# A change to a kernel

A Trainium2 kernel in Tile. Each change is traced through the code before it is run; then its result is given, and at the end why.

## The inputs

From the reference program:

~~~python
D_MODEL = 1024
BATCH = 1
SEQ = 256
DEPTH = 2
GRID_W = 64
CTX_LEN = 256
EPS = 1e-6
N_DIR = 2
D_CONV = D_MODEL // 4
D_MLSTM = D_MODEL // 2
D_LRU = D_MODEL // 4
D_MIX = D_CONV + D_MLSTM + D_LRU
CONV_WIDTH = 31
MLSTM_HEADS = 4
MLSTM_HD = D_MLSTM // MLSTM_HEADS
MLSTM_CHUNK = 128
LRU_HEADS = 4
LRU_BW = D_LRU // LRU_HEADS
LRU_CONV_WIDTH = 4
LRU_C = 8.0
SPLITS = (D_CONV, D_CONV, D_MLSTM, D_MLSTM, D_MLSTM, D_MLSTM,
          N_DIR * MLSTM_HEADS, N_DIR * MLSTM_HEADS, D_LRU, D_LRU)
IN_COLS = sum(SPLITS)
N_GROUPS = 4
EXPERTS_PER_GROUP = 4
N_EXPERTS = N_GROUPS * EXPERTS_PER_GROUP
TOP_K = 2
D_EXPERT = 512
kernel_name = 'hybrid_conv_mlstm_rglru_hmoe_dit'
~~~

The reference program's inputs, by name, type and shape:

~~~text
x: float32 [1, 256, 1024]
c: float32 [1, 1024]
ctx: float32 [1, 256, 1024]
c_ctx: float32 [1024]
w_mod: float32 [2, 1024, 6144]
b_mod: float32 [2, 6144]
norm1_g: float32 [2, 1024]
norm2_g: float32 [2, 1024]
w_in: float32 [2, 1024, 3088]
conv_w: float32 [2, 31, 256]
conv_b: float32 [2, 256]
conv_ln_g: float32 [2, 256]
conv_ln_b: float32 [2, 256]
mlstm_b_i: float32 [2, 2, 4]
mlstm_b_f: float32 [2, 2, 4]
mlstm_norm_g: float32 [2, 512]
lru_conv_w: float32 [2, 2, 4, 256]
lru_conv_b: float32 [2, 2, 256]
lru_w_a: float32 [2, 2, 4, 64, 64]
lru_b_a: float32 [2, 2, 256]
lru_w_x: float32 [2, 2, 4, 64, 64]
lru_b_x: float32 [2, 2, 256]
lru_lambda: float32 [2, 2, 256]
w_out: float32 [2, 1024, 1024]
w_rg: float32 [2, 1024, 4]
b_rg: float32 [2, 4]
w_re: float32 [2, 1024, 16]
b_re: float32 [2, 16]
w_gate: float32 [2, 16, 1024, 512]
w_up: float32 [2, 16, 1024, 512]
w_down: float32 [2, 16, 512, 1024]
final_g: float32 [1024]
~~~

## The kernel

This version passes the check below. Parts that the changes do not touch are left out, as marked.

~~~python
from contextlib import ExitStack
import concourse.bass as bass
import concourse.tile as tile
from concourse import mybir
from concourse._compat import with_exitstack
F32 = mybir.dt.float32
F32R = mybir.dt.float32r
I32 = mybir.dt.int32
AF = mybir.ActivationFunctionType
OP = mybir.AluOpType
AX = mybir.AxisListType
P = 128
D = 1024
KC = 8
NE = 16
# ... lines 16 to 19 left out
C_IDENT, C_MB0, C_MB1, C_TRI0, C_TRI1, C_STRICT, C_IOTA = [128 * i for i in range(7)]
C_MISC = 128 * 7
NCONST = C_MISC + 32
RING = 7
# ... lines 24 to 30 stand in the diff
@with_exitstack
def hybrid_kernel(ctx, tc, x, c, cx, c_ctx, w_mod, b_mod, norm1_g, norm2_g, w_in, conv_w, conv_b, conv_ln_g,
                  conv_ln_b, mlstm_b_i, mlstm_b_f, mlstm_norm_g, lru_conv_w, lru_conv_b, lru_w_a, lru_b_a,
                  lru_w_x, lru_b_x, lru_lambda, w_out, w_rg, b_rg, w_re, b_re, w_gate, w_up, w_down, final_g,
                  consts, out, dbg=None):
    nc = tc.nc
    V, S, G, T = nc.vector, nc.scalar, nc.gpsimd, nc.tensor
    keep = ctx.enter_context(tc.tile_pool(name="keep", bufs=1))
    ring = ctx.enter_context(tc.tile_pool(name="ring", bufs=RING))
    dram = ctx.enter_context(tc.tile_pool(name="dram", bufs=1, space=bass.MemoryType.DRAM))
    box = {}
    def show(name, ap):
        if dbg is not None and name in dbg:
            nc.sync.dma_start(dbg[name], ap)
    Yd = dram.tile([NE - NPE, P, D], F32, name="Yd", tag="Yd")
    cnt = [0]
    def bank(shape=(P, 512)):
        cnt[0] += 1
        return box["ps"].tile(list(shape), F32, tag="ps", name=f"ps{cnt[0]}", bufs=box["nps"])
    def kt(shape, dt=F32, name=None, tag=None, bufs=1):
        return keep.tile(list(shape), dt, name=name, tag=tag or name, bufs=bufs)
    blob = kt([P, NCONST], name="blob")
# ... lines 53 to 60 left out
    mhalf = kt([P, 4], name="mhalf")
# ... lines 62 to 65 left out
    def hload(a, name, tag, pool=None):
        t = (pool or keep).tile([P, 2, D], F32, name=name, tag=tag, bufs=1)
        nc.sync.dma_start(t, halves(a))
        return t
# ... lines 70 to 99 left out
    def columns(gi):
        rt, o = rts[gi]
        pc = kt([P, o], name=f"pc{gi}")
        ps = bank()
        T.transpose(ps[:, :o], rt[:o, :], ident[:o, :o])
        V.tensor_copy(pc, ps[:, :o])
        for name, _ in groups[gi]:
            _, o0, n = col[name]
# ... lines 108 to 148 left out
    wn = [0]
    def wtile(src, shape, pool=None):
# ... lines 151 to 166 left out
        for hf in range(2):
# ... lines 168 to 176 left out
    def mod_mm(l, q, tmp, ws=None):
        ps = bank()
        for hf in range(2):
# ... lines 180 to 184 left out
        mp = tmp.tile([P, 512], F32, tag="t2", name=f"mp{l}_{q}")
# ... lines 186 to 197 left out
    def mod_scale(dst, l, ch, g, a=0, b=KC):
# ... lines 199 to 201 left out
    def gate_rows(l, ch, pool, tag, ms, bufs=1):
        g = {}
        for m in ms:
            t = pool.tile([P, D], F32, tag=tag, name=f"gr{l}_{ch}_{m}", bufs=bufs)
            for hf in range(2):
                ps = bank()
                for f in range(4):
                    k = 8 * ch + 4 * hf + f
                    T.transpose(ps[:, f * P:f * P + P], modc[l][:, k, m:m + 1].to_broadcast([P, P]), ident)
                S.copy(t[:, hf * 512:hf * 512 + 512], ps)
            g[m] = t
        return g
# ... lines 214 to 227 left out
        ps = bank([P, 2, 2, P])
# ... lines 229 to 233 left out
    def norm_ev(ps, kp, m, l, sc, ch, dst, lo, c0, perm, tmp, tag="t2", eng=None, both=None):
# ... lines 235 to 258 left out
        else:
            both.append(([lambda kk=kk: put((S, V)[m], d, kk) for kk in range(2)],
# ... lines 261 to 269 left out
    def thin0(ps, w, srcs, n, ks, last=True, first=True):
        for si, src in enumerate(srcs):
            for k in ks:
                j = k % 4
                T.matmul(ps[32 * j:32 * j + 32, :n], w[:, k, :], src[k // 4][:, k % 4, :n],
                         start=(first and si == 0 and k < 4), stop=(last and si == len(srcs) - 1 and k >= 4))
    def thin1(w, srcs, nt, tmp, name, ps=None):
        n = nt * P
        if ps is None:
            ps = bank()
            thin0(ps, w, srcs, n, range(KC))
        sb = tmp.tile([P, 512], F32, tag="t2", name=f"{name}s")
# ... lines 282 to 288 left out
    def mixer(l, hs, fill):
        last = l == 1
        nseq = 1 if last else 2
        NO = 256 * nseq
        nto = 2 * nseq
        with tc.tile_pool(name=f"mx{l}", bufs=1, reuse_waits="tile") as mx, \
                tc.tile_pool(name=f"mp{l}", bufs=1, space=bass.MemoryType.PSUM, reuse_waits="tile") as mps:
            box["ps"], box["nps"] = mps, 8
            NB = {"t2": 4, "t4": 4, "q4": 6, "sm": 4}
# ... lines 298 to 306 stand in the diff
                return tmp.tile(shape, F32, "t2", f"{name}{l}")
            def sm(name, shape, dt=F32, tag=None):
                return mx.tile(list(shape), dt, name=f"{name}{l}", tag=tag or name)
            def pump(n=1):
                for _ in range(n):
                    late = box.pop("late", None)
                    if fill:
                        box["late"] = fill.pop(0)(tmp)
                    if late:
                        late()
            ngh = sm("ngh", [P, 512])
            def ld_ngh():
                nc.sync.dma_start(ngh, mlstm_norm_g[l].partition_broadcast(P))
            def half_ngh():
                V.tensor_scalar(ngh, ngh, 0.5, None, op0=OP.mult)
            def thin_w():
                w = sm("w16", [P, KC, 32])
# ... lines 324 to 326 left out
            if l == 0:
                mn = tc.manual_schedule(engines=START)
                mn.__enter__()
                box["rows"] = sm("rows", [P, 5, P], tag="D")
                load_rows(0, nc.scalar)
                load_rows(1, nc.scalar)
                for gi in (2, 3, 4):
                    load_rows(gi, nc.gpsimd)
# ... lines 335 to 341 stand in the diff
                    t = t if t is not None else ring.tile([P, KC, 256], F32, tag="w", name="wx")
                    nc.sync.dma_start(t[:, 4 * hf:4 * hf + 4], w_in[l, 512 * hf:512 * hf + 512, 2576:2832]
                                      .rearrange("(k p) f -> p k f", p=P))
                    return t
                wx = [kpart(None, 0)] + [sm("wx" + p, [P, KC, 256], F32R, tag=t) for p, t in (("h", "mixOl"), ("l", "C"))]
# ... lines 347 to 358 left out
                def into(m):
                    h = xin[m]
                    x2 = [t4(f"xs{m}{i}", [P, D]) for i in range(2)]
                    xs.append(norm_nat([h[:, i, :] for i in range(2)], x2, rstd_of(h, sm(f"ss{m}", [P, 3, 2]), x2)))
# ... lines 363 to 366 left out
                def ev(kps):
                    both = []
                    for kp in kps:
                        for m in range(2):
                            norm_ev(pss[kp, m], kp, m, l, s1, 0, uh, ul, 256 * m, False, tmp, "q4", (V, G)[m], both)
                    for hi, _, _ in both:
                        for f in hi:
                            f()
                    for _, un, _ in both:
                        for f in un:
                            f()
                    for _, _, lo in both:
# ... lines 379 to 512 left out
            def gates4():
                AT = t2("AT", (64, 4, P))
# ... lines 515 to 518 left out
                MT = t2("MT", (64, 4, P))
                G.memset(MT, 0.0)
                for n in range(4):
                    for d in range(2):
                        pr = slice(32 * d, 32 * d + 4)
                        i = orders[d][n]
                        a, o = AT[pr, i, :], MT[pr, i, :]
                        if d == 1:
                            a, o = a[:, ::-1], o[:, ::-1]
                        V.tensor_tensor_scan(o, a, a, mp[pr, n:n + 1], op0=OP.max, op1=OP.max)
                        e = P - 1 if d == 0 else 0
                        V.tensor_tensor(mp[pr, n + 1:n + 2], MT[pr, i, e:e + 1], LT[pr, i:i + 1], op=OP.add)
                gt["MT"] = MT
            def gates5():
                pmn = bank([P, 4, 64])
                for i in range(4):
                    T.transpose(pmn[:, i, :], gt["MT"][:, i, :], ident[:64, :64])
                for d in range(2):
                    V.tensor_copy(Mn[:, :, 4 * d:4 * d + 4], pmn[:, :, 32 * d:32 * d + 4])
                V.tensor_tensor(emt, Mn, Bn, op=OP.add)
                S.activation(emt, emt, AF.Exp, scale=-1.0)
            lr = {}
            def lru_taps(ch):
                lr[ch] = xc, th, aa, ti = [q4(f"lr{j}{ch}", [P, 2, 512]) for j in range(4)]
                for d in range(2):
                    ix = (l * 2 + d) * 2 + ch
                    xo = xc[:, d, :].rearrange("p (s t) -> p s t", s=2)
                    for j in range(4):
                        jj = ((l * 2 + d) * 4 + j) * 2 + ch
                        wcol = col["lcw"][:, jj:jj + 1]
                        s0 = j if d == 0 else 6 - j
                        src = xp[:, ch, :, s0:s0 + 256]
                        if j == 0:
                            V.tensor_scalar(xo, src, wcol, col["lcb"][:, ix:ix + 1], op0=OP.mult, op1=OP.add)
                        else:
                            V.scalar_tensor_tensor(xo, src, wcol, xo, op0=OP.mult, op1=OP.add)
            def lru_scan(ch):
                xc, th, aa, ti = lr[ch]
                for d in range(2):
                    ix = (l * 2 + d) * 2 + ch
                    for wi, (dst, bn) in enumerate(((th, "ba"), (ti, "bx"))):
                        ps = bank()
                        T.matmul(ps, bd[:, wi, d, ch, :], xc[:, d, :], start=True, stop=True)
                        S.activation(dst[:, d, :], ps, AF.Tanh, scale=0.5, bias=halfs[bn][:, ix:ix + 1])
                    S.activation(aa[:, d, :], th[:, d, :], AF.Exp, scale=scol[:, ix:ix + 1], bias=scol[:, ix:ix + 1])
                    S.activation(th[:, d, :], th[:, d, :], AF.Tanh, scale=snh[:, ix:ix + 1], bias=snh[:, ix:ix + 1])
                S.activation(th, th, AF.Sqrt)
                V.scalar_tensor_tensor(ti, ti, 1.0, xc, op0=OP.add, op1=OP.mult)
                V.scalar_tensor_tensor(th, aa, 1.0, th, op0=OP.add, op1=OP.mult)
                V.scalar_tensor_tensor(th, th, 0.5, ti, op0=OP.mult, op1=OP.mult)
                lo, cxs = slice(0, 256), slice(256, 512)
                V.tensor_tensor_scan(xc[:, 0, cxs], aa[:, 0, cxs], th[:, 0, cxs], 0.0, op0=OP.mult, op1=OP.add)
                V.tensor_tensor_scan(xc[:, 0, lo], aa[:, 0, lo], th[:, 0, lo], xc[:, 0, 511:512],
                                     op0=OP.mult, op1=OP.add)
                V.tensor_tensor_scan(xc[:, 1, cxs][:, ::-1], aa[:, 1, cxs][:, ::-1], th[:, 1, cxs][:, ::-1], 0.0,
                                     op0=OP.mult, op1=OP.add)
                V.tensor_tensor_scan(xc[:, 1, lo][:, ::-1], aa[:, 1, lo][:, ::-1], th[:, 1, lo][:, ::-1],
                                     xc[:, 1, 256:257], op0=OP.mult, op1=OP.add)
                V.tensor_tensor(rh[:, ch, :], xc[:, 0, :NO], xc[:, 1, :NO], op=OP.add)
            cb = t4("cb", [P, 2, nseq, 286])
            G.memset(cb[:, :, :, 0:15], 0.0)
            G.memset(cb[:, :, :, 271:286], 0.0)
            acc = t4("acc", [P, 2, nseq, 256])
            xp = t4("xp", [P, 2, 2, 262])
            G.memset(xp[:, :, :, 0:3], 0.0)
            G.memset(xp[:, :, :, 259:262], 0.0)
            rh = t4("rh", [P, 2, NO])
            if last:
# ... lines 587 to 593 stand in the diff
                    ps = zps[ch] or zT(wx, ch * P, 512)
                    S.copy(xp[:, ch, :, 3:259], ps.rearrange("p (s t) -> p s t", s=2))
                    if last or ch == 0:
                        (gates2, gates3)[ch]()
                    lru_taps(ch)
            def z_conv(wv, wg, between):
                for ch in range(2):
                    pg = zT(wg, ch * P, NO)
                    tg = t2(f"tg{ch}")
                    S.activation(tg[:, :NO], pg[:, :NO], AF.Tanh, scale=0.5)
                    between[2 * ch]()
                    pv = zT(wv, ch * P, NO)
                    V.scalar_tensor_tensor(cb[:, ch, :, 15:271], tg[:, :NO].rearrange("p (s t) -> p s t", t=256), 1.0,
                                           pv[:, :NO].rearrange("p (s t) -> p s t", t=256), op0=OP.add, op1=OP.mult)
# ... lines 608 to 619 left out
            if last:
                z_conv(w0[0], w0[1], (none,) * 4)
                z_x(wsplit(w_in[l], 2576))
                z_qk(512, qT, NO, DH ** -0.5, chain)
            else:
# ... lines 625 to 627 left out
                z_qk(512, qT, NO, DH ** -0.5, (chain[4], none, none, none))
            z_qk(1024, kT, 512, 1.0, (none,) * 4)
            for ch in range(2):
                for j in range(NTAP):
                    wcol = cwh[:, (l * NTAP + j) * 2 + ch:(l * NTAP + j) * 2 + ch + 1]
                    src = cb[:, ch, :, j:j + 256]
# ... lines 634 to 701 left out
            def chunk_b(n):
                for d in range(2):
# ... lines 704 to 730 left out
                    if outp:
# ... lines 732 to 734 left out
                        for hd in range(4):
                            src = nums[hd // 2][:, hd % 2, 0:P]
# ... lines 737 to 768 left out
            xnat = t4("xnat", [P, nto, 256])
            bst = sm("bst", [P, 4, 6])
            bag = sm("bag", [P, 4, 4])
            def ln_in():
                for i in range(nto):
# ... lines 774 to 781 left out
                    V.tensor_scalar(xnat[:, i, :], flat, bag[:, i, 0:1], bag[:, i, 3:4], op0=OP.subtract, op1=OP.mult)
            def unperm(t, *src):
                if last:
                    return (t.rearrange("p (r w) -> p w r", r=4),
                            *(a.rearrange("p (w r) -> p w r", r=4) for a in src))
                return (t, *src)
            def ln_out():
                for ch in range(2):
                    ps = bank()
                    for i in range(nto):
                        T.transpose(ps[:, i * P:i * P + P], xnat[:, i, ch * P:ch * P + P], ident)
                    ci = slice(2 * l + ch, 2 * l + ch + 1)
                    y, th = t2(f"y{ch}"), t2(f"th{ch}")
                    S.activation(th[:, :NO], ps[:, :NO], AF.Tanh, scale=halfs["lg"][:, ci], bias=halfs["lb"][:, ci])
                    S.activation(y[:, :NO], ps[:, :NO], AF.Identity, scale=halfs["lg"][:, ci], bias=halfs["lb"][:, ci])
                    m = t2(f"mc{ch}")
                    o, a, b = unperm(m[:, :NO], th[:, :NO], y[:, :NO])
# ... lines 799 to 805 stand in the diff
                g1, g2 = t2(f"g1{ch}"), t2(f"g2{ch}")
                S.copy(g1[:, :NO], ps[:, :NO])
                G.tensor_tensor(g2[:, :NO], g1[:, :NO], g1[:, :NO], op=OP.mult)
                G.tensor_tensor(g2[:, :NO], g2[:, :NO], g1[:, :NO], op=OP.mult)
                V.scalar_tensor_tensor(g2[:, :NO], g2[:, :NO], 0.044715, g1[:, :NO], op0=OP.mult, op1=OP.add)
                S.activation(g2[:, :NO], g2[:, :NO], AF.Tanh, scale=0.7978845608028654)
                V.scalar_tensor_tensor(g1[:, :NO], g2[:, :NO], 1.0, g1[:, :NO], op0=OP.add, op1=OP.mult)
                m = t2(f"ml{ch}")
                o, a, b = unperm(m[:, :NO], rh[:, ch, :], g1[:, :NO])
                V.scalar_tensor_tensor(o, a, 0.5, b, op0=OP.mult, op1=OP.mult)
                split(V, mixOh[:, 2 + ch, :], mixOl[:, 2 + ch, :], m[:, :NO])
# ... lines 817 to 823 left out
            def o_tile(i):
                ps = znat(wos, i)
                ogs[i] = og = t2(f"og{i}")
                S.activation(og, ps, AF.Tanh, scale=0.5)
                V.scalar_tensor_tensor(og, og, 1.0, ngh, op0=OP.add, op1=OP.mult)
            def fin_a(i):
                mst = tmp.tile([P, 4, 6], F32, "mst", f"mst{l}_{i}", 2)
                mag = tmp.tile([P, 4, 4], F32, "mag", f"mag{l}_{i}", 2)
# ... lines 832 to 841 left out
            def fin_b(i):
# ... lines 843 to 845 left out
                if last:
                    hi, lo = (m.rearrange("p h (r w) -> p h w r", r=4)[:, :, 32 * i:32 * i + 32, :]
                              for m in (mixM[0], mixM[1]))
                    src = ps.rearrange("p h (w r) -> p h w r", r=4)
                    for hd in range(4):
                        split(V, hi[:, hd], lo[:, hd], src[:, hd])
# ... lines 852 to 855 left out
            if last:
                mixM[0] = sm("mixMh", [P, 4, NO], F32R, tag="C")
                mixM[1] = sm("mixMl", [P, 4, NO], F32R)
            else:
                mixM[0] = sm("mixMh", [P, nto, 4, P], F32R, tag="C")
                mixM[1] = kt([P, nto, 4, P], F32R, name=f"mixMl{l}", tag="hl")
            ot = (0, 1) if last else (2, 3, 0, 1)
            for n, i in enumerate(ot):
# ... lines 864 to 866 left out
                    ln_out()
                if n > 0:
                    fin_b(ot[n - 1])
# ... lines 870 to 876 stand in the diff
            kord = (0, 1, 6, 7, 2, 3, 4, 5)
            def MX(p, k, i):
                if 2 <= k < 6:
                    return mixM[p][:, k - 2, i * P:i * P + P] if last else mixM[p][:, i, k - 2, :]
                return (mixOh, mixOl)[p][:, k % 4, i * P:i * P + P]
            def w_o(qd, ip):
# ... lines 883 to 886 left out
                for i in range(2):
                    j = 0
                    for a, p in ((hi, 0), (lo, 0), (hi, 1)):
                        for k in kord:
                            T.matmul(ps[:, i, :], MX(p, k, 2 * ip + i), a[:, k, :], start=(j == 0),
                                     stop=(j == 3 * KC - 1))
                            j += 1
                yt = t2(f"yt{qd}{ip}", (P, 2, 256))
                V.tensor_tensor(yt, ps, gr[ip][:, None, 256 * qd:256 * qd + 256].to_broadcast([P, 2, 256]),
# ... lines 896 to 900 left out
                if qd == 3:
                    box["r"][ip] = rstd_of(None, kt([P, 3, 2], name=f"sq{l}{ip}", tag=f"sq{ip}"), None, sq[:, ip])
# ... lines 903 to 906 left out
            else:
                hs = [hload(x, "hl", "uLa"), hload(cx, "hc", "uLb")]
                for qd, ip in ((0, 1), (1, 1), (0, 0), (1, 0), (2, 1), (2, 0), (3, 1), (3, 0)):
                    w_o(qd, ip)
            for m, h in enumerate(hs):
                show(f"h{m}_a{l}", h)
        return hs
    def moe(l, hs, fill):
        last = l == 1
        NT = 2 if last else 4
        NTOK = NT * P
# ... lines 918 to 948 stand in the diff
                    if fill:
                        box["late"] = fill.pop(0)(tmp)
                    if late:
                        late()
            if not last:
                vh = mt("vh", [P, NT, D], F32R)
            def flush():
                if "late" in box:
                    box.pop("late")()
            pump(2)
            vT = pair("uT", f"vT{l}")
            xs4 = mt("xs4", [P, NT, D], tag="vh" if last else "vl")
            for mm in range(NT // 2 - 1, -1, -1):
                xs = norm_nat([hs[mm][:, i, :] for i in range(2)], [xs4[:, 2 * mm + i] for i in range(2)], box["r"][mm])
                norm_T(xs, mm, l, s2, 3, vT, None, 256 * mm, False, tmp)
            rs = thin1(box["wr"], [vT], NT, tmp, f"r{l}")
# ... lines 965 to 975 left out
            def first_max(src, oh, mx_):
                V.tensor_reduce(mx_, src, axis=AX.X, op=OP.max)
                V.tensor_tensor(oh, src, bc(mx_), op=OP.is_ge)
# ... lines 979 to 1000 left out
            AAf = AA.rearrange("p i e -> p (i e)")
            pp = bank([P, 2, NT, NE])
            T.matmul(pp[:, 0].rearrange("p i e -> p (i e)"), strict, AAf, start=True, stop=True)
# ... lines 1004 to 1015 stand in the diff
                ps = bank([P, 2, 256])
                for cc in range(2):
                    k = 2 * cp + cc
                    n = 0
                    for i in range(NT):
                        for v in (vh, vl):
                            T.matmul(ps[:, cc, :], v[:, i, k * P:k * P + P], P2[:, i, :], start=(n == 0),
                                     stop=(n == 2 * NT - 1))
                            n += 1
                if cp % 2 == 0:
                    S.copy(XT[:, 2 * cp:2 * cp + 2, :], ps)
                else:
                    V.tensor_copy(XT[:, 2 * cp:2 * cp + 2, :], ps)
            def gather0():
                XT, P2 = st[0]
                pss = [bank([P, 2, 256]) for _ in range(4)]
                for n, v in enumerate((vh, vl)):
                    for cp in range(4):
                        for cc in range(2):
                            k = 2 * cp + cc
                            for i in range(NT):
                                T.matmul(pss[cp][:, cc, :], v[:, i, k * P:k * P + P], P2[:, i, :],
                                         start=(n == 0 and i == 0 and cc == 0),
                                         stop=(n == 1 and i == NT - 1 and cc == 1))
                        if n == 1:
                            (V.tensor_copy, S.copy)[cp % 2](XT[:, 2 * cp:2 * cp + 2, :], pss[cp])
# ... lines 1042 to 1074 left out
            w2 = m1[5]
            V.tensor_tensor(w2, w1, m1[4], op=OP.mult)
# ... lines 1077 to 1082 left out
            V.tensor_tensor(wtmp, A2, bc(w2, NE), op=OP.mult)
            V.tensor_tensor(Wt, Wt, wtmp, op=OP.add)
            if not last:
                fits = mt("fits", [P, NT, NE])
                V.tensor_scalar(fits, pos, float(P) - 0.5, None, op0=OP.is_lt)
                for x in pec:
                    V.memset(fits[:, :, ORDER[x]:ORDER[x] + 1], 0.0)
# ... lines 1090 to 1096 left out
                for cc, A in enumerate((A1, A2)):
# ... lines 1098 to 1107 left out
            V.memset(Wc, 1.0)
            Z, X1 = [Y2], None
            if last:
                X1 = ops.tile([P, 512], F32, name="X1", tag="X1")
# ... lines 1112 to 1130 stand in the diff
            def gu(x, b, ps, ws):
                XT = st[x // 2][0]
                w, q = (64, 512) if b is None else (32, 256)
                c0 = (x % 2) * P + 32 * (b or 0)
                o0 = 256 * ((b or 0) % 2)
                for k in range(KC):
# ... lines 1137 to 1143 stand in the diff
                    V.tensor_tensor(gs.rearrange("p (b f) -> p b f", b=2), ps.rearrange("p (b f) -> p b f", b=2),
                                    Wc[:, x, 2 * b:2 * b + 2].unsqueeze(2).to_broadcast([P, 2, 256]), op=OP.mult)
                else:
                    S.copy(gs, ps)
                return gs
            def act(x, b, gs):
# ... lines 1150 to 1152 left out
                sg = tmp.tile([P, 4, 64], F32, "sg", f"sg{l}_{x}_{b}", 2)
                hT = tmp.tile([P, 4, 64], F32, "hT", f"hT{l}_{x}_{b}", 3)
                S.activation(sg, pt[:, :, 0:64], AF.Silu)
                if x in pec:
                    for j in range(2):
                        fs = slice(2 * j, 2 * j + 2)
                        o = hT[:, :, 32 * j:32 * j + 32].rearrange("p (u k) s -> p k u s", u=2)
                        V.tensor_tensor(o, sg[:, fs].rearrange("p k (u s) -> p k u s", u=2),
                                        pt[:, fs, 64:128].rearrange("p k (u s) -> p k u s", u=2), op=OP.mult)
                else:
                    V.tensor_tensor(hT, sg, pt[:, :, 64:128], op=OP.mult)
                return hT
            def down(b, hT, ps, ws):
                w, q = (64, 512) if b == 0 else (32, 256)
                o0 = 256 if b == 2 else 0
                for k in range(4):
                    if b == 0:
                        hk = hT[:, k, :]
# ... lines 1171 to 1177 stand in the diff
            def prep(x):
                e = ORDER[x]
                pT = bank()
                for i in range(NT):
                    T.transpose(pT[:, i * P:i * P + P], pm1[:, i, e:e + 1].to_broadcast([P, P]), ident)
                pw = pT[:, NT * P:NT * P + 4] if last else bank((P, 4))
                P2 = st[x // 2][1]
                for b in range(4):
                    c0 = (x % 2) * P + 32 * b
                    for i in range(NT):
                        sel = P2[:, i, c0:c0 + 32].bitcast(F32)
                        for r in (64, 96):
                            T.matmul(pw[r:r + 32, b:b + 1], sel, Wt[:, i, e:e + 1], start=(i == 0), stop=(i == NT - 1))
                if last:
# ... lines 1192 to 1198 stand in the diff
                    V.tensor_scalar(PT[:, h], pT[:, 0:NT * P], slotc[h], None, op0=OP.is_equal)
                pt_[x] = PT
            def down_w(b, hT, ws):
# ... lines 1202 to 1208 stand in the diff
                for m in ms:
                    whole = x == NE - 1
                    if whole:
                        t2 = tmp.tile([P, 2, 512], F32, yp, f"yt{l}_{x}_{m}")
                    for h in range(2):
                        if whole:
                            V.tensor_tensor(t2[:, h], Z[h], gr[m][:, 512 * h:512 * h + 512], op=OP.mult)
                            ys[m, h] = [t2[:, h]]
                            continue
                        t = tmp.tile([P, 512], F32, "Y", f"yt{l}_{x}_{m}{h}")
                        y2 = tmp.tile([P, 2, 512], F32R, yp, f"y2{l}_{x}_{m}{h}")
                        V.tensor_tensor(t, Z[h], gr[m][:, 512 * h:512 * h + 512], op=OP.mult)
# ... lines 1221 to 1225 left out
            def to_tokens(x, ys, src, dst=None):
                dst = dst or src
                ts = [2 * m + ii for m in range(NT // 2) if (m, 0) in ys for ii in range(2)]
                for i in ts:
                    for h in range(2):
                        ps = bank()
                        pt = pt_[x][:, h, i * P:i * P + P]
                        for j, y in enumerate(ys[i // 2, h]):
# ... lines 1234 to 1236 left out
                        V.tensor_tensor(dst[i][:, sl], src[i][:, sl], ps, op=OP.add)
            def store(x, b, ps, n_s):
                Y = tmp.tile([P, 512], F32, "Y", f"Y{l}_{x}_{b}")
                if b == 0:
                    S.copy(Y, ps)
                    nc.scalar.dma_start(Yd[x, 0:64, :].rearrange("s (h f) -> h s f", f=512), Y)
                else:
                    V.tensor_copy(Y, ps)
# ... lines 1245 to 1248 left out
            def overflow():
                n_any = nc.values_load(cnti[0:1, NE:NE + 1], min_val=0, max_val=NTOK)
                with tc.If(n_any > P):
# ... lines 1252 to 1256 left out
                    with tc.For_i(0, NE, 1) as ei:
                        def lw(w, k, c0):
                            wn[0] += 1
                            t = tmp.tile([P, 512], F32, "Y", f"w{wn[0]}")
# ... lines 1261 to 1263 left out
                        for m in range(NT // 2):
                            for w in (w_gate, w_up):
                                pw = [bank(), bank()]
                                for k in range(KC):
# ... lines 1268 to 1270 left out
                                    ts = slice(2 * m, 2 * m + 2)
# ... lines 1272 to 1276 left out
                                    vk = tmp.tile([P, 2, P], F32, "hT", f"vk{m}{k}", 3)
# ... lines 1278 to 1291 left out
                                ht = tmp.tile([P, 512], F32, "t2", f"ft{m}{i}")
                                V.tensor_copy(ht, pt)
                                hts.append(ht)
                            for hf in range(2):
# ... lines 1296 to 1300 left out
                                sl = slice(512 * hf, 512 * hf + 512)
                                for i in range(2):
                                    hh = hs[m][:, i, sl]
                                    yt = tmp.tile([P, 512], F32, "t2", f"fy{m}{hf}{i}")
                                    V.tensor_tensor(yt, py[i], gr[m][:, sl], op=OP.mult)
# ... lines 1306 to 1309 left out
            def fetch():
                Yf = Yd.rearrange("e s d -> (e s) d")
                for i in range(NT):
                    if i % 2 == 0:
                        ya = mt(f"ya{i}", [P, 2, 2, D], tag=("vh", "vl")[i // 2])
                    yas.append(ya[:, i % 2])
                    for cc in range(2):
                        G.indirect_dma_start(out=yas[i][:, cc, :], out_offset=None, in_=Yf,
                                             in_offset=bass.IndirectOffsetOnAxis(ap=rowi[:, cc, i:i + 1], axis=0),
                                             bounds_check=(NE - NPE) * P - 1, oob_is_err=False)
            def gate(ts):
                ps = bank()
                T.matmul(ps[:, 0:2 * NT], ident, wsel.rearrange("p c i -> p (c i)"), start=True, stop=True)
                ws2 = mt(f"ws2{ts[0]}", [P, 2, NT])
                V.tensor_copy(ws2, ps[:, 0:2 * NT].rearrange("p (c i) -> p c i", c=2))
                return ts, ws2
            def take(ts, ws2):
                taken[0] += len(ts)
                for i in ts:
                    h, y = hs[i // 2][:, i % 2, :], yas[i]
                    S.activation(y[:, 0, :], y[:, 0, :], AF.Copy, scale=ws2[:, 0, i:i + 1])
                    for hf in range(2):
                        sl = slice(512 * hf, 512 * hf + 512)
                        V.scalar_tensor_tensor(y[:, 0, sl], y[:, 1, sl], ws2[:, 1, i:i + 1], y[:, 0, sl],
                                               op0=OP.mult, op1=OP.add)
                        V.tensor_tensor(y[:, 0, sl], y[:, 0, sl], gr[i // 2][:, sl], op=OP.mult)
                        G.tensor_tensor(y[:, 0, sl], h[:, sl], y[:, 0, sl], op=OP.add)
            def count(x):
                e = ORDER[x]
                return T.value_load(cnti[0:1, e:e + 1], min_val=0, max_val=NTOK)
            n_next = count(0)
            ahead(0)
            for x in range(NE):
                e = ORDER[x]
                ws = load_w(x)
                if last and x == NE - 2:
                    fin = tmp.tile([P, 2, D], F32, "t8", "fin")
                    nc.gpsimd.dma_start(fin[:, 0], final_g.partition_broadcast(P))
                pr = x // 2 + 1
                more = pr < NE // 2
                if more and x % 2 == 0:
                    onehot(pr)
# ... lines 1352 to 1356 left out
                elif not last:
                    if x == pec[0]:
                        fetch()
                    if x == NE - 1:
                        box["w0"] = [wsplit(w_in[1], a) for a in (0, 256)]
                    Z[1:] = [bank()]
                    V.memset(Z[1], 0.0)
                pa = X1 or bank()
                if wide:
                    gu(x, 0, pa, ws)
                    if not last:
                        gu(x, 1, pa, ws)
                    if not last or x == 0:
                        prep(x)
                    with ExitStack() as es:
                        for b in range(1 if last else 2, 4):
                            es.enter_context(tc.If(n_e > 32 * b))
                            gu(x, b, (pa, X2)[b // 2], ws)
                else:
                    gu(x, None, pa, ws)
                    with tc.If(n_e > 64):
                        gu(x, 2, X2, ws)
                        with tc.If(n_e > 96):
                            gu(x, 3, X2, ws)
                ga = evac(x, 0, pa)
                gb = evac(x, 1, X2)
                if last and x == 0:
                    gr = gate_rows(l, 5, mo, "gr", (0,), 1)
# ... lines 1385 to 1414 left out
                if x == OVER:
                    if last:
                        to_tokens(*pend.pop(), totals())
                    else:
                        gr = gate_rows(l, 5, mo, "gr", (0, 1), NT // 2)
# ... lines 1420 to 1450 left out
                xn = tmp.tile([P, 2, D], F32, "t8", "xn")
                ss = [tmp.tile([P, 4], F32, "sm", f"fs{i}") for i in range(2)]
# ... lines 1453 to 1508 left out
def kernel(**inputs):
# ... lines 1510 to 1516 left out
    for name in _INS + ['consts']:
        a = _constants() if name == 'consts' else _np.ascontiguousarray(inputs[name])
        arrays[f"in_{name}_dram"] = a
        args.append(nc.dram_tensor(f"in_{name}_dram", a.shape, _mybir.dt.from_np(a.dtype), kind="ExternalInput").ap())
    for i, (shape, dtype) in enumerate(_OUTS):
        dt = _mybir.dt.from_np(_np.dtype(dtype))
        args.append(nc.dram_tensor(f"out_{i}_dram", shape, dt, kind="ExternalOutput").ap())
# ... lines 1524 to 1528 left out
~~~

## The check

Each version is built for the chip and then run in the instruction-level simulator with its race detector on. The run must end, and the outputs must be finite and agree with the reference within bounds. A version can fail by a data race, a semaphore race, a deadlock, NaN or inf, wrong values, a read of memory that it has not written, or a refusal by the build. The simulator fills memory that was never written with NaN and refuses most reads of bytes that still belong to an earlier tile. Tile gives a tile its slot at its first write; tiles of one tag take their slots in the order in which the code first writes them, while other ready work may be reordered; a deadlock over slots is found when the kernel is built.

## Change 1, to the kernel above

~~~diff
--- before.py
+++ after.py
@@ -24,7 +24,6 @@
 OVER = 3
 NPE = 1
 BP = (2, 3)
-RING2 = (2, 4)
 START = {mybir.EngineType.Activation, mybir.EngineType.DVE, mybir.EngineType.Pool, mybir.EngineType.SP}
 LOE = ((0, 1), (0, 1), (0, 1), (0, 1))
 ORDER = [4 * g + j for j in range(4) for g in (0, 2, 1, 3)]
@@ -298,9 +297,10 @@
             class tmp:
                 @staticmethod
                 def tile(shape, dt, tag, name, bufs=None):
-                    return mx.tile(list(shape), dt, tag=tag, name=name, bufs=bufs or NB[tag])
+                    return (keep if tag == "q4" else mx).tile(list(shape), dt, tag=tag, name=name, bufs=bufs or NB[tag])
             def t4(name, shape):
-                return tmp.tile(shape, F32, "t4", f"{name}{l}")
+                tag, n = ({"xnat": "xp"}.get(name, name), 1) if last else ("t4", 4)
+                return tmp.tile(shape, F32, tag, f"{name}{l}", n)
             def q4(name, shape):
                 return tmp.tile(shape, F32, "q4", f"{name}{l}")
             def t2(name, shape=(P, 512)):
@@ -335,7 +335,7 @@
                 warm = sm("warm", [P, 1])
                 S.activation(warm, onec, AF.Silu)
                 mw = {0: mod_ld(0, 0)}
-                xin = [hload(x, "xl", "hl"), hload(cx, "xc", "B", mx)]
+                xin = [hload(x, "xl", "hl"), hload(cx, "xc", "B")]
                 mw[2] = mod_ld(0, 2)
                 w16 = thin_w()
                 def kpart(t, hf):
@@ -587,7 +587,7 @@
                 qT = sm("qT", [P, 4, 256])
             else:
                 qT = kt([P, 4, 512], name=f"qT{l}", tag="hl")
-            kT = sm("kT", [P, 4, 512], tag="B")
+            kT = kt([P, 4, 512], name=f"kT{l}", tag="B")
             def z_x(wx):
                 gates1()
                 for ch in range(2):
@@ -799,7 +799,10 @@
                     V.scalar_tensor_tensor(o, a, 1.0, b, op0=OP.add, op1=OP.mult)
                     split(V, mixOh[:, ch, :], mixOl[:, ch, :], m[:, :NO])
             wgl = wsplit(w_in[l], 2832)
-            mixOh = sm("mixOh", [P, 4, NO], F32R, tag="B")
+            if last:
+                mixOh = sm("mixOh", [P, 4, NO], F32R)
+            else:
+                mixOh = kt([P, 4, NO], F32R, name=f"mixOh{l}", tag="B")
             mixOl = sm("mixOl", [P, 4, NO], F32R, tag="mixOl")
             def lru_gate(ch):
                 ps = zT(wgl, ch * P, NO)
@@ -870,7 +873,7 @@
             pump(100)
             mod_scale(s2, l, 4, "n2")
             fin_b(ot[-1])
-            gr = gate_rows(l, 2, mx, "q4", (0,) if last else (0, 1), NB["q4"])
+            gr = gate_rows(l, 2, *((mx, "gr", (0,), 1) if last else (keep, "q4", (0, 1), NB["q4"])))
             wo = {}
             sq = sm("sq", [P, 2, 2, 4])
             box["r"] = {}
@@ -918,31 +921,50 @@
         with tc.tile_pool(name=f"mo{l}", bufs=1, reuse_waits="tile") as mo, \
                 tc.tile_pool(name=f"op{l}", bufs=1, space=bass.MemoryType.PSUM, reuse_waits="tile") as ops:
             box["ps"], box["nps"] = ops, 4 if last else 6
-            NB = {"t2": 3, "t4": 2, "gr": NT // 2, "sm": 4, "t8": 2, "Y": 2 if last else 3, "Yp": 2}
-            yp = "Yp" if last else "t4"
+            NB = {"t2": 3, "t4": 2, "q4": 6, "gr": NT // 2, "sm": 4, "t8": 2 if last else 1, "Y": 2 if last else 3, "Yp": 2}
+            yp = "Yp" if last else "q4"
             pec = range(0 if last else NE - NPE, NE)
             def mt(name, shape, dt=F32, tag=None, bufs=1):
                 return mo.tile(list(shape), dt, name=f"{name}{l}", tag=tag or name, bufs=bufs)
             class tmp:
                 @staticmethod
                 def tile(shape, dt, tag, name, bufs=None):
-                    return mo.tile(list(shape), dt, tag=tag, name=name, bufs=bufs or NB[tag])
+                    return (keep if tag == "q4" else mo).tile(list(shape), dt, tag=tag, name=name, bufs=bufs or NB[tag])
             ne = [-1]
-            slots = ["m"] * RING2[l] + (["hl", "uTa", "uTb"], ["uLa", "uLb", "uTa", "uTb"])[l]
-            n_r = 4
-            slots = ["r"] * n_r + slots + ["r"] * (RING - n_r)
+            if last:
+                slots = ["B", "q4", "q4", "q4", "uLa", "uLb", *["r"] * RING, "uTa", "uTb"]
+            else:
+                slots = ["q4", "q4", *["r"] * 4, "hl", "uTa", "uTb", *["r"] * (RING - 4)]
             def ewt(src, shape):
                 wn[0] += 1
                 ne[0] += 1
                 kind = slots[ne[0] % len(slots)]
+                if kind == "q4":
+                    n = shape[1] // 2
+                    ts = [kt([P, n, shape[2]], name=f"w{wn[0]}", tag=kind, bufs=6) for _ in range(2)]
+                    for i, t in enumerate(ts):
+                        nc.sync.dma_start(t, src[:, n * i:n * i + n])
+                    return [t[:, k] for t in ts for k in range(n)]
                 if kind == "r":
                     t = ring.tile(list(shape), F32, tag="w", name=f"w{wn[0]}")
-                elif kind == "m":
-                    t = mo.tile(list(shape), F32, tag="w2", name=f"w{wn[0]}", bufs=RING2[l])
                 else:
                     t = kt(shape, name=f"w{wn[0]}", tag=kind)
                 nc.sync.dma_start(t, src)
-                return t
+                return [t[:, k] for k in range(shape[1])]
+            wt = []
+            def ahead(done, most=6 * NE):
+                while len(wt) < min(most, 6 * done + len(slots)):
+                    x, j = divmod(len(wt), 6)
+                    e = ORDER[x]
+                    if j < 4:
+                        w, hf = (w_gate, w_up)[j % 2], j // 2
+                        src = w[l, e, 512 * hf:512 * hf + 512, :].rearrange("(k p) f -> p k f", p=P)
+                        wt.append(ewt(src, [P, 4, 512]))
+                    else:
+                        hf = j - 4
+                        src = w_down[l, e, 256 * hf:256 * hf + 256, :].rearrange("(k p) f -> p k f", p=P)
+                        wt.append(ewt(src, [P, 2, D]))
+            ahead(0, (4, 6)[l])
             def pump(n=1):
                 for _ in range(n):
                     late = box.pop("late", None)
@@ -1004,12 +1026,15 @@
             T.matmul(pp[:, 1].rearrange("p i e -> p (i e)"), ones, AAf, start=True, stop=True)
             st = {}
             def onehot(pr):
-                P2 = tmp.tile([P, NT, 256], F32R, "t4", f"P2_{l}_{pr}")
+                P2 = tmp.tile([P, NT, 256], F32R, "t4" if last else "q4", f"P2_{l}_{pr}")
                 for j in range(2):
                     e = ORDER[2 * pr + j]
                     for i in range(NT):
                         V.tensor_scalar(P2[:, i, j * P:j * P + P], iota1, pm1[:, i, e:e + 1], None, op0=OP.is_equal)
-                XT = tmp.tile([P, KC, 256], F32, "t8", f"XT{l}_{pr}")
+                if last or pr % 2 == 0:
+                    XT = tmp.tile([P, KC, 256], F32, "t8", f"XT{l}_{pr}")
+                else:
+                    XT = kt([P, KC, 256], name=f"XT{l}_{pr}", tag="B")
                 st[pr] = XT, P2
             def gather(pr, cp):
                 XT, P2 = st[pr]
@@ -1112,19 +1137,6 @@
                 Z.append(ops.tile([P, 512], F32, name="Y3", tag="Y3"))
             for t in [t for t in [X1, X2] + Z if t is not None]:
                 V.memset(t, 0.0)
-            wt = []
-            def ahead(done, less=0):
-                while len(wt) < min(6 * NE, 6 * done + len(slots) - less):
-                    x, j = divmod(len(wt), 6)
-                    e = ORDER[x]
-                    if j < 4:
-                        w, hf = (w_gate, w_up)[j % 2], j // 2
-                        src = w[l, e, 512 * hf:512 * hf + 512, :].rearrange("(k p) f -> p k f", p=P)
-                        wt.append(ewt(src, [P, 4, 512]))
-                    else:
-                        hf = j - 4
-                        src = w_down[l, e, 256 * hf:256 * hf + 256, :].rearrange("(k p) f -> p k f", p=P)
-                        wt.append(ewt(src, [P, 2, D]))
             def load_w(x):
                 g0, u0, g1, u1, d0, d1 = wt[6 * x:6 * x + 6]
                 return [g0, g1, u0, u1, d0, d1]
@@ -1137,7 +1149,7 @@
                     for t in range(P // w):
                         g, f0 = (t, 0) if b is None else (t // 2, 256 * (t % 2))
                         T.matmul(ps[w * t:w * t + w, o0:o0 + q], XT[:, k, c0:c0 + w],
-                                 ws[2 * g + k // 4][:, k % 4, f0:f0 + q], start=(k == 0), stop=(k == KC - 1))
+                                 ws[2 * g + k // 4][k % 4][:, f0:f0 + q], start=(k == 0), stop=(k == KC - 1))
             def evac(x, b, ps):
                 gs = tmp.tile([P, 512], F32, "t2", f"gs{l}_{x}_{b}")
                 if x in pec:
@@ -1171,7 +1183,7 @@
                     else:
                         hk = hT[:, 2 * (b - 1) + k % 2, 32 * (k // 2):32 * (k // 2) + 32]
                     for t in range(P // w):
-                        T.matmul(ps[w * t:w * t + w, o0:o0 + q], hk, ws[4 + k // 2][:, k % 2, q * t:q * t + q],
+                        T.matmul(ps[w * t:w * t + w, o0:o0 + q], hk, ws[4 + k // 2][k % 2][:, q * t:q * t + q],
                                  start=(k == 0), stop=(k == 3))
             pt_ = {}
             pend = []
@@ -1192,7 +1204,7 @@
                     PT = tmp.tile([P, 2, NT * P], F32R, "PT", f"PT{l}_{x}", 2)
                 else:
                     if x == pec[0]:
-                        box["PT"] = tmp.tile([P, 2, 2, NT * P], F32R, "t8", f"PT{l}")
+                        box["PT"] = tmp.tile([P, NPE, 2, NT * P], F32R, "q4", f"PT{l}")
                     PT = box["PT"][:, x - pec[0]]
                 V.tensor_copy(Wc[64:128, x, :], pw[64:128, 0:4])
                 for h in range(2):
@@ -1202,7 +1214,7 @@
                 for k in range(4):
                     for h in range(2):
                         r0 = 64 * (h ^ b)
-                        T.matmul(Z[h][r0:r0 + 64, :], hT[:, k, :], ws[4 + k // 2][:, k % 2, 512 * h:512 * h + 512],
+                        T.matmul(Z[h][r0:r0 + 64, :], hT[:, k, :], ws[4 + k // 2][k % 2][:, 512 * h:512 * h + 512],
                                  start=(k == 0), stop=(k == 3))
             def spread_y(x, ms):
                 ys = {}
~~~

### Trace

1. The hunks in order.
- `RING2` is removed.
- In the mixer, `tmp.tile` sends "q4" to `keep`. For layer 1, `t4` gives each name its own one-slot tag, and "xnat" shares "xp".
- `xc` and `kT` move to the `keep` tag "B". So does layer 0's `mixOh`; layer 1's gets its own `mx` tag.
- `gr` in the mixer becomes `keep` "q4" (layer 0) or `mx` "gr" (layer 1).
- In moe, "q4" joins `NB`, t8 becomes 1 for layer 0, and `yp` becomes "q4" there. `slots` is rewritten, and `ewt` returns a list of per-k slices.
- `ahead` moves up with `most`, and is called early as `ahead(0, (4, 6)[l])`.
- Layer 0's P2 goes to "q4", and odd XT goes to "B".
- `gu`, `down` and `down_w` index the lists. PT becomes `[P, NPE, 2, NT * P]` in "q4".

2. Shapes in "q4". The lru tiles `[P, 2, 512]` take 4 KiB per partition, and so does `gr`, `[P, D]`. P2 is `[P, 4, 256]`, 4 KiB. PT is `[P, 1, 2, 512]`, 4 KiB. A y2 or yt tile is `[P, 2, 512]`, 4 KiB. A gate weight has n = 2, giving `[P, 2, 512]`; a down weight has n = 1, giving `[P, 1, 1024]`. All of these are 4 KiB, and every printed allocation uses 6 bufs, so one slot size and count holds.

3. Does the list indexing fetch the same bytes? For a "q4" gate weight, `ts[0]` is loaded from `src[:, 0:2]` and `ts[1]` from `src[:, 2:4]`. `[t[:, k] for t in ts for k in range(n)]` gives k = 0, 1, 2, 3 in order. `ws[2 * g + k // 4][k % 4][:, f0:f0 + q]` at k = 5 takes entry 1 of the second half, as before. For down weights the list has two entries, read by `[k % 2]`; k = 3 takes `ws[5][1]`. The three printed readers are all converted.

4. Names and scope. `ahead` uses `ORDER`, `slots`, `wt` and `ewt`, all defined above its first call. The old block with `wt = []` is deleted, so `wt` is not reset. `(4, 6)[l]` gives 4 loads for layer 0 and 6 for layer 1. The later `ahead(0)` runs on to 12 or 15 loads: layer 0 has 2 + 4 + 3 + 3 = 12 slots, layer 1 has 1 + 3 + 2 + 7 + 2 = 15. The old lists also had 12 and 15. Whether a call in the left-out lines still passes `less` is not shown.

5. Can "q4" deadlock in layer 0's moe? The first four loads are q4, q4, r, r: four q4 tiles a–d, after the mixer's two `gr` tiles, whose last reader is `w_o`. P2_0 takes the fifth. At x = 0, `onehot(1)` takes the sixth. Loads 12 and 13 (gate and up halves of x = 2) need four slots, which a–d give up after `gu(0, ...)`. Nothing in expert 0 needs loads 12 and 13, so no cycle arises.

Middle trip, x = 2: four weight tiles are live. P2_2 needs one of the two others. P2_0 was last read by gather 0, since layer 0 gives `prep` only to the wide expert as far as printed. P2_1 is read by its gathers before x = 2.

Last trips: loads 84 and 85 feed x = 14. P2_7 stays until `prep(15)`, beside PT and then two yt tiles (x = 15 is `whole`). P2_7, PT and two yt make four, and the weight slots are free after x = 14. Six slots suffice.

6. Layer 1's moe: "q4" carries weights only, because P2 is "t4" and `yp` is "Yp". Loads 1 to 3 fill all six slots. The next round is loads 16 to 18, belonging to expert 2 (index 12–17) and expert 3, and these wait on expert 0's `gu`. Load 0 takes "B", released by layer 1's `kT`. Loads 4 and 5 take uLa and uLb before the norm. Does any moe tile use uL between there and the old position? The printed code takes only `pair("uT", ...)`. The final `hs` cannot sit in uL, since the old slot list already gave uLa and uLb to weights while `hs` was still live.

7. Ring in layer 0: two early "w" tiles are held until expert 0, leaving five for what `pump(2)` loads. Even if each fill step took two and two steps were in flight, four fit. Layer 1's early loads take none.

8. XT with t8 = 1: XT_0 is in t8, XT_1 in B, XT_2 in t8 again. XT_2 is written from x = 2 on, after XT_0's last `gu` at x = 1. XT_1 follows `mixOh` in B, whose readers `w_o` come earlier. XT_3 follows XT_1 likewise. PT was the other printed t8 user of layer 0 and has left. `fin` is last-only; where `xn` sits lies partly in left-out lines, though it feeds the final norm. That closes the single slot on the printed lines.

9. Tag "B" in the mixers: layer 0 writes xc, kT, mixOh in that order, the same chain as under `mx`. Layer 1's `mixOh` has its own tag, so `kT` alone uses B, then moe load 0. Each is 8 KiB: `[P, 2, 1024]`, `[P, 4, 512]`, `[P, 8, 256]`.

10. Layer 1's `t4`: cb, acc, xp and rh each have a slot. xnat waits for xp, whose last readers are `lru_taps` for both channels, called inside `z_x` before `ln_in` is even defined. cb's readers, the taps into acc, never wait on xnat. Whether a left-out `sm` uses one of these tags is not shown.

11. Space. `keep` gains 6 × 4 + 8 = 32 KiB. Layer 0's mixer loses q4 and B, 32. Layer 0's moe loses w2 16, one t8 8 and, if no other user remains, t4 8: 32. Layer 1's moe loses w2 4 × 8 = 32. Layer 1's mixer loses 32, gains gr 4 and mixOh 4, and t4 falls from 4 × 4192 to 2304 + 2048 + 4192 + 2048 bytes, saving 6176: about 2 KiB net growth. The other tiles are left out, so the full total cannot be formed. The matching sums indicate a change made to fit.

12. Ordering of the added DMAs: they are `nc.sync` copies into tracked tiles with both halves read through the tile. The Trainium skill's DMA page says two DMAs through one engine are not ordered and that a reader must wait for the completion semaphore. Here the two halves are separate tiles with disjoint bytes, and each matmul reads a tile whose wait Tile generates.

13. Weighing. No printed line gives a fault. The riskiest new access is the early weight load into shared "q4" slots; `kt(..., tag=kind, bufs=6)` with the live count of step 5 closes it. Residual risk lies in space, or in unseen t4, t8 and uL users that would end in a slot deadlock. The forecast is a pass.

Verdict before the run: it passes the check (chance of passing: 73 in 100).

### Result

The version passed the check.

## Why change 1 passed

A near version deadlocked:

~~~text
DeadlockException: Deadlock detected!
Tile vT1a_9908 (needed by I-9918, InstActivation from kernel.py::247) is waiting for a slot of tag 'uTa' of pool 'keep' (bufs=1); all of that tag's slots are held by w268_9904.
Tile vT1b_9909 (needed by I-9932, InstActivation from kernel.py::247) is waiting for a slot of tag 'uTb' of pool 'keep' (bufs=1); all of that tag's slots are held by w269_9906.
Tile w270_10399 (needed by I-10400, InstDMACopy from kernel.py::951) is waiting for a slot of tag 'w2' of pool 'mo1' (bufs=4); all of that tag's slots are held by w255_9878, w256_9880, w257_9882, w258_9884.
[cut]
~~~

From that version to this one (the hunks that bear on the fault; 14 others are left out):

~~~diff
--- before.py
+++ after.py
@@ -933,25 +930,29 @@
                 @staticmethod
                 def tile(shape, dt, tag, name, bufs=None):
-                    return mo.tile(list(shape), dt, tag=tag, name=name, bufs=bufs or NB[tag])
+                    return (keep if tag == "q4" else mo).tile(list(shape), dt, tag=tag, name=name, bufs=bufs or NB[tag])
             ne = [-1]
             if last:
-                slots = [*["m"] * RING2[l], "uLa", "uLb", *["r"] * RING, "uTa", "uTb"]
+                slots = ["B", "q4", "q4", "q4", "uLa", "uLb", *["r"] * RING, "uTa", "uTb"]
             else:
-                slots = ["r"] * 4 + ["m"] * RING2[l] + ["hl", "uTa", "uTb"] + ["r"] * (RING - 4)
+                slots = ["q4", "q4", *["r"] * 4, "hl", "uTa", "uTb", *["r"] * (RING - 4)]
             def ewt(src, shape):
                 wn[0] += 1
                 ne[0] += 1
                 kind = slots[ne[0] % len(slots)]
+                if kind == "q4":
+                    n = shape[1] // 2
+                    ts = [kt([P, n, shape[2]], name=f"w{wn[0]}", tag=kind, bufs=6) for _ in range(2)]
+                    for i, t in enumerate(ts):
+                        nc.sync.dma_start(t, src[:, n * i:n * i + n])
+                    return [t[:, k] for t in ts for k in range(n)]
                 if kind == "r":
                     t = ring.tile(list(shape), F32, tag="w", name=f"w{wn[0]}")
-                elif kind == "m":
-                    t = mo.tile(list(shape), F32, tag="w2", name=f"w{wn[0]}", bufs=RING2[l])
                 else:
                     t = kt(shape, name=f"w{wn[0]}", tag=kind)
                 nc.sync.dma_start(t, src)
-                return t
+                return [t[:, k] for k in range(shape[1])]
             wt = []
-            def ahead(done, less=0):
-                while len(wt) < min(6 * NE, 6 * done + len(slots) - less):
+            def ahead(done, most=6 * NE):
+                while len(wt) < min(most, 6 * done + len(slots)):
                     x, j = divmod(len(wt), 6)
                     e = ORDER[x]
@@ -964,6 +965,5 @@
                         src = w_down[l, e, 256 * hf:256 * hf + 256, :].rearrange("(k p) f -> p k f", p=P)
                         wt.append(ewt(src, [P, 2, D]))
-            if last:
-                ahead(0)
+            ahead(0, (4, 6)[l])
             def pump(n=1):
                 for _ in range(n):
@@ -1348,6 +1351,5 @@
                 return T.value_load(cnti[0:1, e:e + 1], min_val=0, max_val=NTOK)
             n_next = count(0)
-            if not last:
-                ahead(0)
+            ahead(0)
             for x in range(NE):
                 e = ORDER[x]
~~~

The likeliest break is the weight prefetch moved to the top of the expert stage. A weight tile loaded there keeps its slot until its expert's matmuls run, and those need `XT`, hence the gather and its `P2`, hence the routing, which `thin1` starts from `vT = pair("uT", f"vT{l}")`. An early load must therefore not take `uTa` or `uTb`.

`ahead(0, (4, 6)[l])` ensures that. Layer 1's first six entries of `slots` are "B", three "q4", "uLa", "uLb"; layer 0's first four are two "q4" and two "r". The remaining loads come from the later `ahead(0)`, after `vT` has been written and used.

The near version called `ahead(0)` early for the last layer, so it issued all of `len(slots)`: 4 "m", 2 uL, 7 "r", 2 uT, fifteen loads, w255 to w269. The fourteenth and fifteenth are `w268` and `w269`, which the message names as holding `uTa` and `uTb` while `vT1a` and `vT1b` wait. `w270` wraps back to "m" and waits for expert 0's `w255` to `w258`, a consequence of the same stall.

The deciding rule, a slot stays with its tile until its last reader, comes from the code and the message. The near build stopped before any program existed.

On a chip. No chip run of this version is shown, and a pass in the simulator leaves that open.

The trace in hindsight. Step 6 decides layer 1: it lists the early loads as B, q4 and uL and names `pair("uT", ...)` as the next taker. It never says that the cap of 6 is what leaves out uTa and uTb, entries fourteen and fifteen of that list, so the main risk is closed only in passing. The recount for layer 0 (12 loads in step 4, four early q4 tiles in step 5) holds.

Step 7 rested on a guess about what each fill step allocates; steps 6, 8, 9 and 10 leaned partly on left-out lines. The pass settles the doubts on a leftover `less`, on space, and on unseen users of t8, t4 and uL as far as the build and simulator go.

To carry over. When a prefetch is moved ahead of the code that produces its consumer's input, list the slot tags of exactly the loads issued early. Check that none is a tag which that input still has to take, unless the tag has slots enough for both.
